# A change to a kernel

A Trainium2 kernel in raw Bass. Each change is traced through the code before it is run; then its result is given, and at the end why.

## The inputs

From the reference program:

~~~python
D_MODEL = 1024
BATCH = 1
SEQ = 256
DEPTH = 1
DEC_BATCH = 8
DEC_SEQ = 4
PAST_LEN = 2048
PAGE_SIZE = 128
D_MIX = D_MODEL
D_RET = D_MIX // 2
D_MOBA = D_MIX - D_RET
RET_HEADS = 4
RET_DK = D_RET // RET_HEADS
RET_DV = D_RET // RET_HEADS
RET_CHUNK = 128
MOBA_HEADS = 8
MOBA_HD = D_MOBA // MOBA_HEADS
MOBA_BLOCK = 256
MOBA_TOPK = 3
MOBA_Q_BLOCK = 64
N_EXPERTS = 32
TOP_K = 4
D_FF = D_MODEL
SWIGLU_LIMIT = 7.0
SWIGLU_ALPHA = 1.702
ROPE_BASE = 10000.0
EPS = 1e-5
D_IN = 4 * D_RET + 3 * D_MOBA
SPLIT_POINTS = (D_RET, 2 * D_RET, 3 * D_RET, 4 * D_RET, 4 * D_RET + D_MOBA, 4 * D_RET + 2 * D_MOBA)
NEG = -1e30
kernel_name = 'hymba_retention_moba_moe_step'
_drawn_inputs = setup_inputs
def setup_inputs(seed: int = 0) -> dict:
    key = jax.random.key(seed)
    ks = jax.random.split(key, 18)
    f32 = jnp.float32
    n_pages = PAST_LEN // PAGE_SIZE
    n_used = DEC_BATCH * n_pages
    n_phys = n_used + n_used // 4
    def nrm(k, shape, s):
        return jax.random.normal(k, shape, f32) * s
    return {
        'x_prompt': nrm(ks[0], (BATCH, SEQ, D_MODEL), 1.0),
        'x_sample': nrm(ks[1], (DEC_BATCH, DEC_SEQ, D_MODEL), 1.0),
        'cache_k': nrm(ks[2], (DEPTH, n_phys, PAGE_SIZE, MOBA_HEADS, MOBA_HD), 1.0),
        'cache_v': nrm(ks[3], (DEPTH, n_phys, PAGE_SIZE, MOBA_HEADS, MOBA_HD), 1.0),
        'state_ret': nrm(ks[4], (DEPTH, DEC_BATCH, RET_HEADS, RET_DK, RET_DV), 0.3),
        'page_table': jax.random.permutation(ks[5], n_phys)[:n_used].reshape(DEC_BATCH, n_pages).astype(jnp.int32),
        'norm1_g': 1.0 + nrm(ks[6], (DEPTH, D_MODEL), 0.02),
        'w_in': nrm(ks[7], (DEPTH, D_MODEL, D_IN), D_MODEL ** -0.5),
        'ret_norm_g': 1.0 + nrm(ks[8], (DEPTH, D_RET), 0.02),
        'w_out': nrm(ks[9], (DEPTH, D_MIX, D_MODEL), D_MIX ** -0.5),
        'norm2_g': 1.0 + nrm(ks[10], (DEPTH, D_MODEL), 0.02),
        'router_w': nrm(ks[11], (DEPTH, D_MODEL, N_EXPERTS), D_MODEL ** -0.5),
        'router_b': nrm(ks[12], (DEPTH, N_EXPERTS), 0.01),
        'w_gate_up': nrm(ks[13], (DEPTH, N_EXPERTS, D_MODEL, 2 * D_FF), D_MODEL ** -0.5),
        'b_gate_up': nrm(ks[14], (DEPTH, N_EXPERTS, 2 * D_FF), 0.01),
        'w_down': nrm(ks[15], (DEPTH, N_EXPERTS, D_FF, D_MODEL), D_FF ** -0.5),
        'b_down': nrm(ks[16], (DEPTH, N_EXPERTS, D_MODEL), 0.01),
        'final_norm_g': 1.0 + nrm(ks[17], (D_MODEL,), 0.02),
    }
def setup_inputs(seed=0):
    import zlib
    import numpy as np
    out = dict(_drawn_inputs(seed))
    spreads = {}
    factors = {'b_gate_up': 8.0, 'b_down': 8.0, 'final_norm_g': 2.853}
    for name, (base, spread) in spreads.items():
        noise = np.random.default_rng([zlib.crc32(name.encode()), seed]).standard_normal(out[name].shape)
        drawn = base * np.exp(spread * noise) if base else spread * noise
        out[name] = __import__('jax').numpy.asarray(drawn.astype(out[name].dtype))
    for name, factor in factors.items():
        out[name] = (out[name] * factor).astype(out[name].dtype)
    return out
~~~

## The kernel

This version passes the check below. Parts that the changes do not touch are left out, as marked.

~~~python
from contextlib import ExitStack
import numpy as np
import concourse.bass as bass
from concourse import mybir
F32 = mybir.dt.float32
I32 = mybir.dt.int32
U32 = mybir.dt.uint32
ALU = mybir.AluOpType
ACT = mybir.ActivationFunctionType
AXX = mybir.AxisListType.X
P = 128
D = 1024
KC = D // P
LP = 256
NS = 32
SEQS = 8
PAGES = 16
TILES = 3
TOK = LP + NS
COLS = (P, P, NS)
# ... lines 21 to 28 left out
EPS = 1e-5
RH = 4
MH = 8
SCALE = 64 ** -0.5
# ... lines 33 to 38 left out
GAMMA = [1.0 - 2.0 ** (-5 - h) for h in range(RH)]
def shape_constants():
    parts = []
    def put(name, a):
        full = np.zeros((P, a.shape[1]), np.float32)
# ... lines 44 to 49 stand in the diff
    ang = [(p.astype(np.float32)[:, None] * inv[None]).astype(np.float32) for p in pos]
    for name, f in (("cos", np.cos), ("sin", np.sin)):
        t = np.zeros((P, TILES * half), np.float32)
        for n, a in enumerate(ang):
            t[: len(a), n * half:(n + 1) * half] = f(a.astype(np.float64))
        put(name, t)
    lg = np.log1p(-np.exp2(-5.0 - np.arange(RH)))
    n = np.arange(P)
    rel = n[None, :] - n[:, None]
    decay = [np.where(rel >= 0, np.exp(np.maximum(rel, 0) * g), 0.0) * KSCALE for g in lg]
    put("decay", np.concatenate(decay, 1))
    seq, step = np.arange(NS) // 4, np.arange(NS) % 4
    same = seq[:, None] == seq[None, :]
    srel = step[None, :] - step[:, None]
    put("decay_s", np.concatenate(
        [np.where(same & (srel >= 0), np.exp(np.maximum(srel, 0) * g), 0.0) * KSCALE for g in lg], 1))
    qd = np.zeros((P, TILES * RH))
    kd = np.zeros((P, TILES * RH))
    for t in range(TILES):
        m, chunk = (n, P) if t < 2 else (step, 4)
        qd[: len(m), t * RH:(t + 1) * RH] = np.exp((m[:, None] + 1.0) * lg)
        kd[: len(m), t * RH:(t + 1) * RH] = np.exp((chunk - 1.0 - m[:, None]) * lg) * KSCALE
    put("q_dec", qd)
    put("k_dec", kd)
    put("causal", np.where(n[None, :] <= n[:, None], 0.0, NEG))
    own = np.full((P, 2, NS), NEG)
    for g in range(2):
        for r in range(P):
            s, i = 4 * g + r // 32, r % 4
            own[r, g, 4 * s:4 * s + i + 1] = 0.0
    put("own_mask", own.reshape(P, -1))
    put("seq_mask", (seq[:, None] == np.arange(SEQS)[None]) * 1.0)
    valid = np.ones((P, TILES))
# ... lines 83 to 89 stand in the diff
    put("ones", np.ones((P, P)))
    table, at = {"late": (first_late, 0)}, 0
    for name, a in parts:
        table[name] = (at, a.shape[1])
        at += a.shape[1]
    return table, np.ascontiguousarray(np.concatenate([a for _, a in parts], 1))
class Ring:
    def __init__(self, banks, full, empty):
        self.banks, self.full, self.empty, self.n, self.base = banks, full, empty, 0, 0
    def bank(self):
        return self.banks[self.n % 2]
# ... lines 101 to 103 left out
    def filled(self, instruction):
        instruction.then_inc(self.full, 1)
        self.n += 1
        return self.n
    def wait_full(self, eng):
        eng.wait_ge(self.full, self.base + (self.n + 1))
    def emptied(self, instruction):
        instruction.then_inc(self.empty, 1)
        self.n += 1
        return self.n
# ... lines 114 to 118 left out
def build_kernel(nc, t, table, outs):
    with ExitStack() as ctx:
        def sem(name):
            return ctx.enter_context(nc.semaphore(name))
        ncols = table["late"][0]
        late_cols = sum(c for _, c in table.values()) - ncols
        WORDS = 53176
        arena = ctx.enter_context(nc.sbuf_tensor("arena", [P, WORDS], F32))
        psum = ctx.enter_context(nc.psum_tensor("psum", [P, 8, 512], F32))
        def at(start, *dims):
            flat = arena[:, start:start + int(np.prod(dims))]
            if len(dims) == 1:
                return flat
            names = "abcd"[:len(dims)]
            return flat.rearrange(f"p ({' '.join(names)}) -> p {' '.join(names)}",
                                  **dict(zip(names, dims)))
# ... lines 135 to 137 left out
        DN = 16384
        dn = at(DN, KC, D)
        kt_sb = at(DN, 2, 4, 4, P)
        x_sb = at(DN + 4096, TILES, D)
        pt_prompt = at(DN, 24, P)
        s_prompt = at(DN + 4096, 24, P)
        rot_q = at(DN, TILES, RH, P)
        rot_k = at(DN + 1536, TILES, RH, P)
        rq_t = at(DN + 3072, RH, TOK)
        rk_t = at(DN + 4224, RH, TOK)
        k_dec = at(DN + 5376, TILES, RH, P)
# ... lines 149 to 151 left out
        consts = at(C0, ncols)
        def const(name):
            a, n = table[name]
            return consts[:, a:a + n]
        ident = const("ident")
        cur = C0 + ncols
        gain = at(cur, 20); cur += 20
        gain_in = at(cur, P); cur += P
        stat = at(cur, 64); cur += 64
# ... lines 161 to 163 left out
        page_sb = at(cur, SEQS * PAGES)[0:1].bitcast(I32); cur += SEQS * PAGES
# ... lines 165 to 167 left out
        HT = cur; cur += 2304
        h_t = at(HT, KC, TOK)
        Z = cur; cur += 4608
        z = at(Z, 3, TILES, 512)
# ... lines 172 to 178 left out
        MX = cur; cur += 2304
        mix_t = at(MX, KC, TOK)
# ... lines 181 to 185 left out
        tmp = at(Q, TILES, RH, P)
# ... lines 187 to 189 left out
        qdm = at(HT, RH, SEQS, 36)
        qdm_flat = at(HT, RH, 288)
        qd_t = at(HT + 1152, RH, P)
        st2 = at(HT + 1664, RH, P)
        v_blk = at(SR, SEQS, P)
        y = at(SR, TILES, D)
        f_gain = at(SR + 3072, D)
        h2_t = at(HT, KC, TOK)
        hn = at(Z, TILES, D)
        out2 = at(Z + 3072, D)
        xt = at(KV, KC, P)
        x_nat = at(KV + 1024, D)
# ... lines 202 to 206 left out
        sel = at(KV + 4608, TILES, 2, SLOTS)
        selg = at(KV + 4992, TILES, 2, SLOTS)
        sgt = at(KV + 5376, TILES * P)
        esel = at(KV + 5760, 2, SLOTS)
        bgu = at(KV + 5888, F2)
        assert KV + 5888 + F2 <= HT
        y_out = hn
        lg = at(Q, TILES, E)
        top_v = at(Q + 96, TILES, 8)
        top_i = at(Q + 120, TILES, 8).bitcast(U32)
        top_f = at(Q + 144, TILES, 4)
        top_w = at(Q + 156, TILES, 4)
        hot = at(Q + 168, TILES, 4, E)
        hotw = at(Q + 552, TILES, 4, E)
        picked = at(Q + 936, TILES, E)
# ... lines 222 to 225 left out
        before = at(Q + 1114, 2, 64)
# ... lines 227 to 231 left out
        picked_off = at(Q + 2594, TILES, E)
        late = at(Q + 3328 - late_cols, late_cols)
        assert Q + 3328 - late_cols >= Q + 2690
        def late_const(name):
            a, n = table[name]
            return late[:, a - ncols:a - ncols + n]
        iota, earlier, ones = late_const("iota"), late_const("earlier"), late_const("ones")
        rw = at(C0 + table["cos"][0], KC, E)
        rb = at(C0 + table["cos"][0] + KC * E, E)
        assert (KC + 1) * E <= table["cos"][1] + table["sin"][1]
        rankm = at(MX + 288, TILES, E + 2)
        gates = at(MX + 390, TILES, E + 2)
        x_p = t["x_prompt"][0].rearrange("(t p) d -> p t d", p=P)
        x_s = t["x_sample"].rearrange("s i d -> (s i) d")
        w_in = t["w_in"][0].rearrange("(k p) e -> p k e", p=P)
        w_out = t["w_out"][0].rearrange("(k p) e -> p k e", p=P)
        w_gu = t["w_gate_up"][0]
        w_dn = t["w_down"][0]
        ck = t["cache_k"][0].rearrange("n p h d -> n p (h d)")
        cv = t["cache_v"][0].rearrange("n p h d -> n p (h d)")
        n_phys = ck.shape[0]
# ... lines 253 to 267 stand in the diff
        v_used, o_norm = sem("v_used"), sem("o_norm")
        p_bias, p_exp, p_probs = map(sem, ("p_bias", "p_exp", "p_probs"))
        mvs_ready, mk_stored, mv_stored = map(sem, ("mvs_ready", "mk_stored", "mv_stored"))
        rot_done, kdec_ready, qdec_ready, vblk_ready = map(sem, (
            "rot_done", "kdec_ready", "qdec_ready", "vblk_ready"))
        state_new, state_stored, st2_ready = map(sem, ("state_new", "state_stored", "st2_ready"))
        sig_ready, var_ready, std_ready, ret_ready = map(sem, (
            "sig_ready", "var_ready", "std_ready", "ret_ready"))
        wo_full, y_zero, y_ready, y_std, y_rstd, hn_ready = map(sem, (
            "wo_full", "y_zero", "y_ready", "y_std", "y_rstd", "hn_ready"))
        lg_full, d4_ready, e4_ready, gates_ready, rank_full = map(sem, (
            "lg_full", "d4_ready", "e4_ready", "gates_ready", "rank_full"))
        gt_full, rank_ready, moe_zero = map(sem, ("gt_full", "rank_ready", "moe_zero"))
        over_ready, work_ready = sem("over_ready"), sem("work_ready")
        gu_in = [sem(f"gu_in{i}") for i in range(KC)]
        dn_in = [sem(f"dn_in{i}") for i in range(4)]
        gu_used, dn_used, u_read, esel_ready = map(sem, (
            "gu_used", "dn_used", "u_read", "esel_ready"))
        glu_ready, sigm_ready, a_ready, at_full, at_ready, out_ready = map(sem, (
            "glu_ready", "sigm_ready", "a_ready", "at_full", "at_ready", "out_ready"))
        comb_full, comb_added, sgt_full, sgt_ready = map(sem, (
            "comb_full", "comb_added", "sgt_full", "sgt_ready"))
        lin_ready, selg_eq, qdm_zero = sem("lin_ready"), sem("selg_eq"), sem("qdm_zero")
        sel_ready, selg_ready, x_full, xnat_ready, xt_full, xt_ready = map(sem, (
            "sel_ready", "selg_ready", "x_full", "xnat_ready", "xt_full", "xt_ready"))
        picked_ready = sem("picked_ready")
        sq_ready, f_rstd, yo_ready, stored = map(sem, ("sq_ready", "f_rstd", "yo_ready", "stored"))
# ... lines 295 to 303 left out
        def _(pe):
            A = Ring((0, 1), a_full, a_empty)
            V = Ring((2, 3), d_full, d_empty)
            mm, tr = nc.tensor.matmul, nc.tensor.transpose
            def transposes(ring, blocks, rows=P):
                ring.wait_empty(pe)
                b = ring.bank()
# ... lines 311 to 316 left out
            def project(b):
# ... lines 318 to 321 left out
                for tile, ring in ((0, A), (1, V)):
                    ring.wait_empty(pe)
                    for k in range(KC):
                        last = mm(psum[:, ring.bank(), :], lhs[:, k, tile * P:(tile + 1) * P],
# ... lines 326 to 329 left out
                for k in range(KC):
                    for j in range(4):
                        last = mm(psum[NS * j:NS * (j + 1), ring.bank(), 0:P],
# ... lines 333 to 335 left out
                mark[f"block{b}"] = (ring.full, ring.n)
# ... lines 337 to 341 left out
            def z_transposes(slot, sample_ring, before=()):
                got = []
                for tile, ring in ((0, A), (1, V), (2, sample_ring)):
                    r = COLS[tile]
                    n = transposes(ring, [z[0:r, slot, tile, c * P:(c + 1) * P] for c in range(4)], r)
                    got.append((ring, n))
                return got
            pe.sem_inc(qk_done, 2)
            pe.sem_inc(s_evac, 1)
            pe.sem_inc(u_read, 1)
            pe.wait_ge(consts_in, 16)
# ... lines 353 to 362 stand in the diff
            mq = project(0)
            mk = project(1)
            evacuated(mq)
            mqt = z_transposes(0, A)
            evacuated(mk)
# ... lines 368 to 370 left out
            pe.wait_ge(qblk_ready, 1)
# ... lines 372 to 412 left out
            def own_transposes(g):
                pe.wait_ge(own_probs, g + 1)
                V.wait_empty(pe)
                return V.filled(tr(psum[0:NS, V.bank(), 0:P], own_s[:, g, :], ident))
# ... lines 417 to 440 left out
            for u in range(6):
                V.wait_empty(pe)
                heads = HEADS0[4 * u:4 * u + 4] if u < 2 else HEADS1[2 * (u - 2):2 * (u - 2) + 2]
                for n, h in enumerate(heads):
                    r = 64 * (h % 2)
                    tile, w = (0, P) if u < 2 else (1, LP)
                    last = mm(psum[:, V.bank(), n * w:(n + 1) * w],
# ... lines 448 to 462 left out
            for half, ring in ((0, A), (1, V)):
                ring.wait_empty(pe)
                b = ring.bank()
# ... lines 466 to 477 left out
            mark["prompt_o"] = [(A.full, A.n), (V.full, V.n)]
# ... lines 479 to 489 left out
            for src, sample_ring in ((rot_q, A), (rot_k, V)):
                for tile, ring in ((0, A), (1, V), (2, sample_ring)):
                    r = COLS[tile]
# ... lines 493 to 615 left out
            pe.wait_ge(router_in, 32)
# ... lines 617 to 646 left out
            def combine(m):
                pe.wait_ge(sgt_ready, m + 1)
                pe.wait_ge(out_ready, m * 2 + 1)
                for u in range(6):
# ... lines 651 to 653 left out
                    w = COLS[tile]
# ... lines 655 to 657 left out
            def pair(n, ahead):
                pe.wait_ge(xt_ready, n + (1 if ahead else 2))
                pe.wait_ge(esel_ready, n + (1 if ahead else 2))
                for e in range(2):
                    pe.wait_ge(u_read, n * 2 + (e + 1))
                    lhs = slice(SLOTS * e, SLOTS * (e + 1))
# ... lines 664 to 714 left out
            pe.sem_inc(out_ready, 1)
            pe.sem_inc(sgt_full, 1)
# ... lines 717 to 730 left out
        def _(act):
            A = Ring((0, 1), a_full, a_empty)
            chain = [0]
            def link(ins):
                chain[0] += 1
                ins.then_inc(act_step, 1)
                act.wait_ge(act_step, chain[0])
            def copy(out, in_, scale=1.0):
                return nc.scalar.activation(out, in_, ACT.Copy, scale=scale)
            def evacuate(out, rows=P, width=512):
                A.wait_full(act)
                A.emptied(copy(out, psum[0:rows, A.bank(), 0:width]))
            def evacuate_sample(out):
                A.wait_full(act)
                for j in range(4):
                    ins = copy(out[:, P * j:P * (j + 1)], psum[NS * j:NS * (j + 1), A.bank(), 0:P])
                A.emptied(ins)
            def evacuate_scaled(dst, w, tile, chunks, gains):
                A.wait_full(act)
                for n, k in enumerate(chunks):
                    ins = copy(dst[:, k, tile * P:tile * P + w],
                               psum[:, A.bank(), n * w:(n + 1) * w], scale=gains[:, k:k + 1])
                A.emptied(ins)
            def evacuate_t(dst, tile):
                w = COLS[tile]
                A.wait_full(act)
                A.emptied(copy(dst[:, 0:4, tile * P:tile * P + w],
# ... lines 758 to 787 stand in the diff
                    A.loop(i * 8)
                    for j in range(4):
                        for s in range(2):
                            if s == 0:
                                act.wait_ge(qk_done, i * 4 + (16 * g + j + 1))
                            evacuate(kt_sb[:, j % 2, s].rearrange("p c t -> p (c t)"))
                    act.wait_ge(qk_done, i * 4 + (16 * g + 4 + 2))
                    copy(s_raw[:, g, bass.ds(i * 512, 512)], psum[:, 4, :]).then_inc(s_evac, 1)
                A.leave(4, 8)
            def probabilities(g):
                act.wait_ge(soft_bias, g + 1)
                for b in range(8):
                    s = s_raw[:, g, 256 * b:256 * (b + 1)]
                    ins = nc.scalar.activation(s, s, ACT.Exp, bias=sm[:, g, 24 + b:25 + b],
                                               scale=SCALE, accum_out=sm[:, g, 40 + b:41 + b])
                ins.then_inc(probs_ready, 1)
                nc.scalar.activation(own_s[:, g, :], own_s[:, g, :], ACT.Exp,
                                     bias=sm[:, g, 32:33], scale=SCALE,
                                     accum_out=sm[:, g, 48:49]).then_inc(own_probs, 1)
            def evacuate_pt(v):
                if v >= 2:
# ... lines 809 to 815 stand in the diff
                ins = nc.scalar.activation(s_prompt[:, b, :], s_prompt[:, b, :], ACT.Exp,
                                           bias=pm[:, 16 + b:17 + b], scale=SCALE,
                                           accum_out=pm[:, 32 + b:33 + b])
            for h in range(MH):
                s = s_prompt[:, 8 + 2 * h:10 + 2 * h, :]
                ins = nc.scalar.activation(s, s, ACT.Exp, bias=pm[:, 24 + h:25 + h], scale=SCALE,
                                           accum_out=pm[:, 40 + h:41 + h])
# ... lines 823 to 829 stand in the diff
                evacuate(pt_prompt[:, 4 * u:4 * u + 4, :].rearrange("p b t -> p (b t)"))
            probabilities(1)
            A.wait_full(act)
            A.emptied(copy(mix_t[:, 4:6, 0:LP], psum[:, A.bank(), :].rearrange("p (c w) -> p c w", c=2)))
# ... lines 834 to 843 stand in the diff
            evacuate_t(rk_t, 0)
            evacuate(qd_t.rearrange("p h t -> p (h t)"))
            evacuate_pt(5)
            evacuate(st1.rearrange("p h t -> p (h t)"))
            act.wait_ge(qdec_ready, 1)
            act.wait_ge(kdec_ready, 1)
            def evacuate_retention(tile):
                evacuate(ret_o[0:COLS[tile], tile].rearrange("p h d -> p (h d)"), rows=COLS[tile])
# ... lines 852 to 859 left out
            nc.scalar.activation(stat[:, 36:48], stat[:, 24:36], ACT.Sqrt, scale=1.0 / P,
                                 bias=const("eps")).then_inc(std_ready, 1)
# ... lines 862 to 864 left out
            def root(n, tile):
                act.wait_ge(y_ready, n + 1)
                link(nc.scalar.activation(x_nat, y[:, tile, :], ACT.Square,
                                          accum_out=stat[:, 9 + tile:10 + tile]))
                nc.scalar.activation(stat[:, 12 + tile:13 + tile], stat[:, 9 + tile:10 + tile], ACT.Sqrt,
                                     scale=1.0 / D, bias=const("eps")).then_inc(y_std, 1)
            def scaled(n, tile):
                act.wait_ge(y_rstd, n + 1)
                copy(hn[:, tile, :], y[:, tile, :], scale=stat[:, 15 + tile:16 + tile])\
# ... lines 874 to 888 left out
            def gathered(n):
                act.wait_ge(x_full, n + 1)
                copy(x_nat.rearrange("p (a b) -> p a b", a=2), psum[:, 3:5, :]).then_inc(xnat_ready, 1)
            def gathered_t(n):
                act.wait_ge(xt_full, n + 1)
                for k in range(KC):
                    ins = copy(xt[:, k, :], psum[:, 6 + k // 4, P * (k % 4):P * (k % 4 + 1)],
                               scale=gain[:, 8 + k:9 + k])
                ins.then_inc(xt_ready, 1)
            def pair(n, ahead):
                for e in range(2):
                    act.wait_ge(glu_ready, n * 2 + (e + 1))
                    nc.scalar.activation(sg_sb, g_sb, ACT.Sigmoid, scale=ALPHA).then_inc(sigm_ready, 1)
                    if e == 0:
                        act.wait_ge(sgt_full, n + 2)
                        copy(sgt, psum[:, 7, 0:TILES * P]).then_inc(sgt_ready, 1)
# ... lines 905 to 907 left out
                    copy(at_sb.rearrange("p q t -> p (q t)"), psum[:, 5, :]).then_inc(at_ready, 1)
# ... lines 909 to 911 left out
                    for g in range(2):
                        ins = copy(out2[64 * e:64 * (e + 1), 512 * g:512 * (g + 1)],
                                   psum[64 * g:64 * (g + 1), 2, :])
                    ins.then_inc(out_ready, 1)
# ... lines 916 to 927 left out
            for tile in range(3):
                act.wait_ge(comb_added, more * 6 + (6 * PAIRS + 2 * (tile + 1)))
                link(nc.scalar.activation(x_nat, y[:, tile, :], ACT.Square,
                                          accum_out=stat[:, 50 + tile:51 + tile]))
                nc.scalar.activation(stat[:, 53 + tile:54 + tile], stat[:, 50 + tile:51 + tile], ACT.Sqrt,
                                     scale=1.0 / D, bias=const("eps")).then_inc(sq_ready, 1)
        @block.vector
        def _(dve):
# ... lines 936 to 938 left out
            def link(ins):
                chain[0] += 1
                ins.then_inc(dve_step, 1)
                dve.wait_ge(dve_step, chain[0])
            def evacuate(out, rows=P, width=512):
                V.wait_full(dve)
                V.emptied(v.tensor_copy(out, psum[0:rows, V.bank(), 0:width]))
            def evacuate_sample(out):
                V.wait_full(dve)
                for j in range(4):
                    ins = v.tensor_copy(out[:, P * j:P * (j + 1)], psum[NS * j:NS * (j + 1), V.bank(), 0:P])
                V.emptied(ins)
            def evacuate_scaled(dst, w, tile, chunks, gains):
                V.wait_full(dve)
                for n, k in enumerate(chunks):
                    ins = v.tensor_scalar(dst[:, k, tile * P:tile * P + w],
                                          psum[:, V.bank(), n * w:(n + 1) * w],
                                          gains[:, k:k + 1], None, ALU.mult)
                V.emptied(ins)
            def evacuate_t(dst, tile):
                w = COLS[tile]
                V.wait_full(dve)
# ... lines 961 to 979 stand in the diff
                with dve.Fori(0, 4) as i:
                    V.loop(i * 8)
                    for j in range(4):
                        for s in range(2, 4):
                            if s == 2:
                                dve.wait_ge(qk_done, i * 4 + (16 * g + j + 1))
                            evacuate(kt_sb[:, j % 2, s].rearrange("p c t -> p (c t)"))
                V.leave(4, 8)
            def choose(g):
# ... lines 989 to 991 left out
                gate, peak, bias = w[:, 0:8], w[:, 8:16], w[:, 24:32]
# ... lines 993 to 999 left out
                link(v.tensor_tensor(eq, eq, const("before8").rearrange("p (j i) -> p j i", j=8), ALU.mult))
                link(v.tensor_tensor(gt, gt, eq, ALU.add))
                link(v.reduce_sum(w[:, 16:24], gt, axis=AXX))
                link(v.tensor_scalar(bias, w[:, 16:24], 2.5, NEG, ALU.is_gt, ALU.mult))
                link(v.tensor_tensor(peak, peak, bias, ALU.add))
# ... lines 1005 to 1007 left out
                link(v.tensor_scalar(w[:, 32:33], w[:, 33:34], -SCALE, None, ALU.mult))
                v.tensor_scalar(bias, bias, w[:, 32:33], None, ALU.add).then_inc(soft_bias, 1)
            def normalise(g):
# ... lines 1011 to 1013 left out
                link(v.reciprocal(w[:, 50:51], w[:, 49:50]))
                dve.wait_ge(v_used, 16 * (g + 1))
                v.tensor_scalar(o_sb[g], psum[:, 6 + g, :], w[:, 50:51], None, ALU.mult).then_inc(o_norm, 1)
            def heads_to_mix(g):
                V.wait_full(dve)
                ps = psum[:, V.bank(), :].rearrange("p (c s h i) -> p c s h i", c=4, s=4, h=MH)
                for c in range(4):
                    for u in range(2):
                        dst = mix_t[64 * u:64 * (u + 1), 4 + c, LP + 16 * g:LP + 16 * (g + 1)]
                        ins = v.tensor_copy(dst.rearrange("p (s i) -> p s i", s=4),
                                            ps[64 * u:64 * (u + 1), c, :, 2 * c + u, :])
                V.emptied(ins)
# ... lines 1026 to 1032 stand in the diff
            for u in range(6):
                V.wait_full(dve)
                if u < 2:
                    ins = v.tensor_tensor(s_prompt[:, 4 * u:4 * u + 4, :],
                                          psum[:, V.bank(), :].rearrange("p (b t) -> p b t", b=4),
                                          causal.unsqueeze(1).broadcast_to([P, 4, P]), ALU.add)
                else:
                    h = 2 * (u - 2)
                    dst = s_prompt[:, 8 + 2 * h:12 + 2 * h, :].rearrange("p (h b) t -> p h b t", h=2)
                    src = psum[:, V.bank(), :].rearrange("p (h b t) -> p h b t", h=2, b=2)
                    v.tensor_copy(dst[:, :, 0, :], src[:, :, 0, :])
                    ins = v.tensor_tensor(dst[:, :, 1, :], src[:, :, 1, :],
                                          causal.unsqueeze(1).broadcast_to([P, 2, P]), ALU.add)
                n = V.emptied(ins)
            dve.wait_ge(d_empty, n)
            v.reduce_max(pm[:, 0:8], s_prompt[:, 0:8, :], axis=AXX)
# ... lines 1049 to 1055 stand in the diff
                            pm[:, 48:56].unsqueeze(2).broadcast_to([P, 8, P]), ALU.mult)
            s1 = s_prompt[:, 8:24, :].rearrange("p (h b) t -> p h (b t)", h=8)
            v.tensor_tensor(s1, s1, pm[:, 56:64].unsqueeze(2).broadcast_to([P, 8, LP]), ALU.mult)\
                .then_inc(p_probs, 1)
            for u in range(1, 6, 2):
                evacuate(pt_prompt[:, 4 * u:4 * u + 4, :].rearrange("p b t -> p (b t)"))
            choose(1)
            V.wait_full(dve)
            V.emptied(v.tensor_copy(mix_t[:, 6:8, 0:LP],
# ... lines 1065 to 1075 stand in the diff
            evacuate_t(rk_t, 1)
            evacuate_t(rk_t, 2)
            dve.wait_ge(qdm_zero, 1)
            V.wait_full(dve)
            V.emptied(v.tensor_copy(
                qdm[:, :, :, 0:4],
                psum[:, V.bank(), 0:P].rearrange("p (h s i) -> p h s i", h=RH, s=SEQS)))
            for tile in range(2):
                V.wait_full(dve)
                V.emptied(v.tensor_tensor(sc_p[:, tile].rearrange("p h t -> p (h t)"), psum[:, V.bank(), :],
                                          const("decay"), ALU.mult))
            V.wait_full(dve)
            V.emptied(v.tensor_tensor(sc_s[0:NS].rearrange("p h t -> p (h t)"), psum[0:NS, V.bank(), 0:P],
                                      const("decay_s")[0:NS], ALU.mult))
            V.wait_full(dve)
            dve.wait_ge(*mark["st1"])
            for h in range(RH):
                ins = v.scalar_tensor_tensor(st2[:, h, :], st1[:, h, :], GAMMA[h] ** P,
                                             psum[:, V.bank(), h * P:(h + 1) * P], ALU.mult, ALU.add)
            dve.wait_ge(d_empty, V.emptied(ins))
            dve.sem_inc(st2_ready, 1)
            def new_states(h):
                for half in range(2):
                    V.wait_full(dve)
                    s = state[:, 4 * half:4 * half + 4, h, :]
                    V.emptied(v.scalar_tensor_tensor(
                        s, s, GAMMA[h] ** 4, psum[:, V.bank(), :].rearrange("p (s d) -> p s d", s=4),
                        ALU.mult, ALU.add))
# ... lines 1104 to 1110 left out
            link(v.tensor_scalar(red, red, 1.0 / P, None, ALU.mult))
            link(v.tensor_tensor(ro, ro, red.unsqueeze(2).broadcast_to([P, 12, P]), ALU.subtract))
            link(v.tensor_tensor(tm, ro, ro, ALU.mult))
            link(v.reduce_sum(stat[:, 24:36], tm, axis=AXX))
            dve.sem_inc(var_ready, 1)
# ... lines 1116 to 1118 left out
            link(v.tensor_tensor(sg, sg, zg, ALU.mult))
            link(v.tensor_tensor(ro, ro, sg, ALU.mult))
            dve.wait_ge(std_ready, 1)
            link(v.reciprocal(red, stat[:, 36:48]))
            v.tensor_tensor(tm, ro, red.unsqueeze(2).broadcast_to([P, 12, P]), ALU.mult)\
# ... lines 1124 to 1127 left out
            dve.sem_inc(state_new, 1)
# ... lines 1129 to 1132 left out
            lo, hi = slice(0, 512), slice(512, D)
            def inverse(n, tile):
                dve.wait_ge(y_std, n + 1)
                v.reciprocal(stat[:, 15 + tile:16 + tile], stat[:, 12 + tile:13 + tile]).then_inc(y_rstd, 1)
# ... lines 1137 to 1154 left out
            def one_hot(n, slots, first, gated):
                dst = selg if gated else sel
                wide = [P, TILES, 2, SLOTS]
# ... lines 1158 to 1165 left out
                v.tensor_tensor(dst, dst, w, ALU.mult).then_inc(selg_ready, 1)
            dve.wait_ge(moe_zero, 1)
            dve.wait_ge(router_in, 32)
            dve.wait_ge(late_in, 16)
            for tile in (0, 2, 1):
                w = COLS[tile]
# ... lines 1172 to 1179 left out
                ins = v.reduce_sum(picked[:, tile, :], hot[:, tile].rearrange("p k e -> p e k"), axis=AXX)
                if tile == 2:
                    link(ins)
                    ins = v.tensor_scalar(picked[:, tile, :], picked[:, tile, :],
                                          const("valid")[:, 2:3], None, ALU.mult)
                ins.then_inc(picked_ready, 1)
            v.tensor_tensor(top_w, top_v[:, :, 0:4], top_v[:, :, 0:1].broadcast_to([P, TILES, 4]),
                            ALU.subtract).then_inc(d4_ready, 1)
            dve.wait_ge(picked_ready, 3)
            link(v.tensor_scalar(picked_off, picked, -BIG, BIG, ALU.mult, ALU.add))
# ... lines 1190 to 1198 left out
            valid = const("valid").unsqueeze(2).broadcast_to([P, TILES, E])
            dve.wait_ge(e4_ready, 1)
            link(v.reduce_sum(stat[:, 56:59], top_w, axis=AXX))
            link(v.reciprocal(stat[:, 59:62], stat[:, 56:59]))
            link(v.tensor_tensor(top_w, top_w, stat[:, 59:62].unsqueeze(2).broadcast_to([P, TILES, 4]), ALU.mult))
            link(v.tensor_tensor(hotw12, hot12,
                                 top_w.rearrange("p t k -> p (t k)").unsqueeze(2).broadcast_to([P, 12, E]),
                                 ALU.mult))
            link(v.reduce_sum(gates[:, :, 0:E], hotw.rearrange("p t k e -> p t e k"), axis=AXX))
            v.tensor_tensor(gates[:, :, 0:E], gates[:, :, 0:E], valid, ALU.mult).then_inc(gates_ready, 1)
# ... lines 1209 to 1218 left out
            def pair(n, ahead):
                for e in range(2):
# ... lines 1221 to 1229 left out
                    v.scalar_tensor_tensor(l_sb, l_sb, 1.0, g_sb, ALU.add, ALU.mult)\
# ... lines 1231 to 1233 left out
                    v.tensor_tensor(a_sb, l_sb, sg_sb, ALU.mult).then_inc(a_ready, 1)
# ... lines 1235 to 1238 left out
            def added(n, units=range(6)):
                for i in units:
                    tile, half = i // 2, i % 2
                    w = COLS[tile]
# ... lines 1243 to 1246 left out
            v.tensor_copy(sgt[0:E, :], psum[0:E, 2, 0:TILES * P]).then_inc(sgt_ready, 1)
# ... lines 1248 to 1255 left out
            with dve.If(more > 0):
# ... lines 1257 to 1269 left out
                for m, what in enumerate((pair_of[0:1, :], r1)):
# ... lines 1271 to 1273 left out
                    link(v.tensor_tensor(w1, w1, f1.unsqueeze(1).broadcast_to([1, EXTRA, 64]), ALU.mult))
                    link(v.tensor_tensor(w1, w1, what.unsqueeze(1).broadcast_to([1, EXTRA, 64]), ALU.mult))
# ... lines 1276 to 1292 left out
            def final_norm(tile):
                w = COLS[tile]
                dve.wait_ge(sq_ready, tile + 1)
                r = stat[:, 53 + tile:54 + tile]
                v.reciprocal(r, r).then_inc(f_rstd, 1)
                dve.wait_ge(f_rstd, tile + 1)
                v.scalar_tensor_tensor(y_out[0:w, tile, :], y[0:w, tile, :], r[0:w], f_gain[0:w, :],
                                       ALU.mult, ALU.mult).then_inc(yo_ready, 1)
# ... lines 1301 to 1307 left out
        def _(pool):
            g_ = nc.gpsimd
            chain = [0]
            def link(ins):
                chain[0] += 1
# ... lines 1313 to 1318 stand in the diff
            wait_all(pool, mark["mq_t"])
            for c in range(4):
                for u in range(2):
                    h = 2 * c + u
                    ins = g_.tensor_copy(q_blk[64 * u:64 * (u + 1), :, c, 4 * h:4 * h + 4],
                                         mq_t[64 * u:64 * (u + 1), c, LP:TOK].rearrange("p (s i) -> p s i", s=SEQS))
            ins.then_inc(qblk_ready, 1)
            def store(prompt, sampled, slot, done):
                pool.dma_start(prompt[0, 0].rearrange("(t p) h d -> p t (h d)", p=P),
                               z[:, slot, 0:2, :]).then_inc(done, 16)
                pool.dma_start(sampled[0].rearrange("s i h d -> (s i) (h d)"),
                               z[0:NS, slot, 2, :]).then_inc(done, 16)
            wait_all(pool, mark["z1"])
            store(outs[2], outs[5], 1, mk_stored)
            wait_all(pool, mark["z2"])
            g_.tensor_copy(mv_s[0:NS, :], z[0:NS, 2, 2, :]).then_inc(mvs_ready, 1)
# ... lines 1335 to 1340 stand in the diff
                wait_all(pool, waits)
                src = z[:, slot].rearrange("p t (h d) -> p t h d", h=RH)
                x1, x2 = src[:, :, :, 0:64], src[:, :, :, 64:128]
                o1, o2 = dst[:, :, :, 0:64], dst[:, :, :, 64:128]
                g_.tensor_tensor(t1, x2, sin, ALU.mult)
                g_.tensor_tensor(o1, x1, cos, ALU.mult)
                g_.tensor_tensor(t2, x1, sin, ALU.mult)
                link(g_.tensor_tensor(o2, x2, cos, ALU.mult))
                g_.tensor_tensor(o1, o1, t1, ALU.subtract)
                link(g_.tensor_tensor(o2, o2, t2, ALU.add))
                pool.sem_inc(rot_done, 1)
            qd = const("q_dec").rearrange("p (t h) -> p t h", t=TILES)
            kd = const("k_dec").rearrange("p (t h) -> p t h", t=TILES)
            g_.tensor_tensor(q_dec, rot_q[:, 1:3], qd[:, 1:3].unsqueeze(3).broadcast_to([P, 2, RH, P]),
                             ALU.mult).then_inc(qdec_ready, 1)
            g_.tensor_tensor(k_dec, rot_k, kd.unsqueeze(3).broadcast_to([P, TILES, RH, P]),
                             ALU.mult).then_inc(kdec_ready, 1)
            pool.wait_ge(*mark["block6"])
            link(g_.memset(qdm_flat.rearrange("p a b -> p (a b)"), 0.0))
            pool.sem_inc(qdm_zero, 1)
            pool.wait_ge(*mark["pt3"])
            wait_all(pool, mark["z5"])
            for h in range(RH):
                if h:
                    pool.wait_ge(*mark[f"vblk{h - 1}"])
                g_.tensor_tensor(v_blk[0:NS],
                                 z[0:NS, 2, 2, h * P:(h + 1) * P].unsqueeze(1).broadcast_to([NS, SEQS, P]),
                                 const("seq_mask")[0:NS].unsqueeze(2).broadcast_to([NS, SEQS, P]),
                                 ALU.mult).then_inc(vblk_ready, 1)
# ... lines 1370 to 1376 left out
            pool.sem_inc(y_zero, 1)
# ... lines 1378 to 1381 left out
            link(g_.memset(out2, 0.0))
            pool.sem_inc(moe_zero, 1)
            pool.wait_ge(*mark["w_out"])
            g_.memset(rankm.rearrange("p a b -> p (a b)"), BIG)
            link(g_.memset(gates.rearrange("p a b -> p (a b)"), 0.0))
# ... lines 1387 to 1399 stand in the diff
                src = w_in[:, :, 512 * BLOCKS[b]:512 * (BLOCKS[b] + 1)] if b < 7 else \
                    w_out[:, :, 512 * (b - 7):512 * (b - 6)]
                sp.dma_start(win[:, b % 3], src).then_inc(win_in[b % 3], 16)
            def load_pages(cache, g, i, wait):
                pages = []
                for s in range(4):
                    row = page_sb[0:1, bass.ds(i * 4 + PAGES * (4 * g + s), 4)]
                    pages.append(nc.values_load_multi_w_load_instructions(
                        row, engines=[sp.engine], min_val=0, max_val=n_phys - 1)[1])
                for j in range(4):
                    wait(j)
                    for s in range(4):
                        sp.dma_start(kv[:, j, s, :], cache[bass.ds(pages[s][j], 1)].rearrange("a p n -> p (a n)"))\
                            .then_inc(kv_in[j], 16)
# ... lines 1414 to 1422 stand in the diff
            load_block(4)
            k_pages(0, 1)
            load_block(5)
            k_pages(0, 2)
            k_pages(0, 3)
            with sp.Fori(0, 4) as i:
                k_pages(1, i)
            for v in range(8):
# ... lines 1431 to 1436 left out
                if v == 0:
                    sp.dma_start(state.rearrange("p s h v -> p (s h) v"),
                                 t["state_ret"][0].rearrange("s h k v -> k (s h) v")).then_inc(state_in, 16)
                    load_block(6)
                if v == 2:
                    load_block(7)
                if v == 4:
                    load_block(8)
# ... lines 1445 to 1456 left out
            sp.dma_start(rw, t["router_w"][0].rearrange("(k p) e -> p k e", p=P)).then_inc(router_in, 16)
            sp.dma_start(rb, t["router_b"][0:1].partition_broadcast(P).rearrange("p a e -> p (a e)"))\
                .then_inc(router_in, 16)
            sp.wait_ge(*mark["pt7"])
            sp.wait_ge(y_zero, 1)
            sp.dma_start(y[:, 0:2, :], x_p).then_inc(y_in, 16)
            sp.dma_start(y[0:NS, 2, :], x_s).then_inc(y_in, 16)
# ... lines 1464 to 1468 left out
            sp.dma_start(late, t["shape_consts"][:, ncols:ncols + late_cols]).then_inc(late_in, 16)
# ... lines 1470 to 1509 left out
_INS = ["x_prompt", "x_sample", "cache_k", "cache_v", "state_ret", "page_table", "norm1_g", "w_in",
# ... lines 1511 to 1514 left out
def kernel(**inputs):
# ... lines 1516 to 1518 left out
    arrays = {name: np.ascontiguousarray(inputs[name]) for name in _INS}
    table, arrays["shape_consts"] = shape_constants()
# ... lines 1521 to 1524 left out
    build_kernel(nc, tensors, table, outs)
    r = _run(nc, [arrays], core_ids=[0])
    return tuple(r.results[0][f"out_{i}"] for i in range(len(_OUTS)))
~~~

## The check

Each version is built for the chip and then run in the instruction-level simulator with its race detector on. The run must end, and the outputs must be finite and agree with the reference within bounds. A version can fail by a data race, a semaphore race, a deadlock, NaN or inf, wrong values, a read of memory that it has not written, or a refusal by the build. The simulator fills memory that was never written with NaN and refuses most reads of bytes that still belong to an earlier tile.

## Change 1, to the kernel above

~~~diff
--- before.py
+++ after.py
@@ -44,6 +44,7 @@
         full[: a.shape[0]] = a
         parts.append((name, full))
     put("ident", np.eye(P))
+    put("eps", np.full((P, 1), EPS))
     half = 64
     inv = (np.float32(10000.0) ** (-np.arange(half, dtype=np.float32) / half)).astype(np.float32)
     pos = [np.arange(P), P + np.arange(P), PAGES * P + np.arange(NS) % 4]
@@ -83,7 +84,6 @@
     valid[NS:, 2] = 0.0
     put("before8", np.tile(np.tril(np.ones((8, 8)), -1).reshape(1, 64), (P, 1)))
     put("valid", valid)
-    put("eps", np.full((P, 1), EPS))
     first_late = sum(a.shape[1] for _, a in parts)
     put("iota", np.tile(np.arange(ROUNDS * SLOTS, dtype=np.float32), (P, 1)))
     put("earlier", np.triu(np.ones((P, P)), 1))
@@ -253,15 +253,16 @@
         BLOCKS = [4, 5, 6, 0, 1, 2, 3]
         SLOT = [0, 1, 2, 0, 1, 2, 0]
         late_in, st2_stored = sem("late_in"), sem("st2_stored")
-        consts_in, x_in, gains_in, pages_in, router_in = map(sem, (
-            "consts_in", "x_in", "gains_in", "pages_in", "router_in"))
+        consts_in, gains_in, pages_in, router_in = map(sem, (
+            "consts_in", "gains_in", "pages_in", "router_in"))
+        x_in = [sem(f"x_in{i}") for i in range(TILES)]
         win_in = [sem(f"win_in{i}") for i in range(3)]
         kv_in = [sem(f"kv_in{i}") for i in range(4)]
         state_in, y_in, fg_in, bias_in = map(sem, ("state_in", "y_in", "fg_in", "bias_in"))
         a_full, a_empty, d_full, d_empty = map(sem, ("a_full", "a_empty", "d_full", "d_empty"))
         act_step, dve_step, pool_step = map(sem, ("act_step", "dve_step", "pool_step"))
         zeroed = sem("zeroed")
-        x_rstd, x_scaled, qblk_ready = map(sem, ("x_rstd", "x_scaled", "qblk_ready"))
+        x_rms, x_rstd, x_scaled, qblk_ready = map(sem, ("x_rms", "x_rstd", "x_scaled", "qblk_ready"))
         own_full, own_ready = sem("own_full"), sem("own_ready")
         qk_done, s_evac = sem("qk_done"), sem("s_evac")
         soft_bias, probs_ready, own_probs = map(sem, ("soft_bias", "probs_ready", "own_probs"))
@@ -353,10 +354,10 @@
             pe.wait_ge(gains_in, 48)
             transposes(V, [gain_in[0:20, :]], 20)
             for tile in range(2):
-                pe.wait_ge(x_scaled, tile + 1)
+                pe.wait_ge(x_in[tile], 16)
                 for ring, k0 in ((A, 0), (V, 4)):
                     n = transposes(ring, [x_sb[:, tile, k * P:(k + 1) * P] for k in range(k0, k0 + 4)])
-            pe.wait_ge(x_scaled, 3)
+            pe.wait_ge(x_scaled, 1)
             n_x = transposes(A, [x_sb[0:NS, 2, k * P:(k + 1) * P] for k in range(KC)], NS)
             pe.wait_ge(a_empty, n_x)
             pe.wait_ge(d_empty, V.n)
@@ -758,30 +759,37 @@
                                psum[:, A.bank(), 0:4 * w].rearrange("p (c w) -> p c w", c=4)))
             act.wait_ge(zeroed, 1)
             act.wait_ge(consts_in, 16)
-            act.wait_ge(x_in, 32)
-            for tile in range(3):
+            def square(tile):
                 r = COLS[tile]
-                ins = nc.scalar.activation(at(HT + 1024 * (tile % 2), D)[0:r], x_sb[0:r, tile, :], ACT.Square,
-                                           accum_out=stat[0:r, tile:tile + 1])
-                link(ins)
-            nc.scalar.activation(stat[:, 3:6], stat[:, 0:3], ACT.Sqrt, scale=1.0 / D,
-                                 bias=const("eps")).then_inc(x_rstd, 1)
-            act.wait_ge(x_rstd, 2)
-            for tile in range(3):
-                r = COLS[tile]
-                copy(x_sb[0:r, tile, :], x_sb[0:r, tile, :], scale=stat[0:r, 6 + tile:7 + tile])\
-                    .then_inc(x_scaled, 1)
+                act.wait_ge(x_in[tile], 16)
+                link(nc.scalar.activation(at(MX, D)[0:r], x_sb[0:r, tile, :], ACT.Square,
+                                          accum_out=stat[0:r, tile:tile + 1]))
+            def square_root(tiles):
+                nc.scalar.activation(stat[:, 3 + tiles.start:3 + tiles.stop], stat[:, tiles], ACT.Sqrt,
+                                     scale=1.0 / D, bias=const("eps")).then_inc(x_rms, 1)
+            square(2)
+            square_root(slice(2, 3))
+            act.wait_ge(x_rstd, 1)
+            copy(x_sb[0:NS, 2, :], x_sb[0:NS, 2, :], scale=stat[0:NS, 8:9]).then_inc(x_scaled, 1)
             act.wait_ge(d_empty, 1)
             evacuate_scaled(h_t, P, 0, range(4), gain)
             evacuate_scaled(h_t, P, 1, range(4), gain)
             evacuate_scaled(h_t, NS, 2, range(KC), gain)
-            evacuate(z[:, 0, 0, :])
+            square(0)
+            square(1)
+            square_root(slice(0, 2))
+            act.wait_ge(x_rstd, 2)
+            act.wait_ge(zeroed, 2)
+            def evacuate_block(slot):
+                A.wait_full(act)
+                A.emptied(copy(z[:, slot, 0, :], psum[:, A.bank(), :], scale=stat[:, 6:7]))
+            evacuate_block(0)
             evacuate_sample(z[0:NS, 0, 2, :])
-            evacuate(z[:, 1, 0, :])
+            evacuate_block(1)
             evacuate_t(mq_t, 0)
             evacuate_t(mq_t, 2)
             evacuate_t(mk_t, 0)
-            evacuate(z[:, 2, 0, :])
+            evacuate_block(2)
             evacuate_sample(z[0:NS, 2, 2, :])
             for g in range(2):
                 with act.Fori(0, 4) as i:
@@ -809,7 +817,7 @@
                     act.wait_ge(v_used, 4 * (v - 1))
                 evacuate(pt_sb[:, v % 2, :])
             probabilities(0)
-            evacuate(z[:, 0, 0, :])
+            evacuate_block(0)
             evacuate_pt(0)
             act.wait_ge(p_bias, 1)
             for b in range(MH):
@@ -823,7 +831,7 @@
             ins.then_inc(p_exp, 1)
             evacuate_pt(1)
             act.wait_ge(mk_stored, 32)
-            evacuate(z[:, 1, 0, :])
+            evacuate_block(1)
             evacuate_sample(z[0:NS, 1, 2, :])
             evacuate_pt(2)
             for u in range(0, 6, 2):
@@ -834,10 +842,10 @@
             evacuate_pt(3)
             act.wait_ge(mv_stored, 32)
             act.wait_ge(mvs_ready, 1)
-            evacuate(z[:, 2, 0, :])
+            evacuate_block(2)
             evacuate_pt(4)
             act.wait_ge(rot_done, 1)
-            evacuate(z[:, 0, 0, :])
+            evacuate_block(0)
             evacuate_sample(z[0:NS, 0, 2, :])
             evacuate_t(rq_t, 0)
             evacuate_t(rq_t, 2)
@@ -961,19 +969,28 @@
                 V.emptied(v.tensor_copy(dst[:, 0:4, tile * P:tile * P + w],
                                         psum[:, V.bank(), 0:4 * w].rearrange("p (c w) -> p c w", c=4)))
             evacuate(gain, width=20)
-            dve.wait_ge(x_rstd, 1)
-            v.reciprocal(stat[:, 6:9], stat[:, 3:6]).then_inc(x_rstd, 1)
+            dve.wait_ge(x_rms, 1)
+            v.reciprocal(stat[:, 8:9], stat[:, 5:6]).then_inc(x_rstd, 1)
             dve.wait_ge(d_empty, 1)
             evacuate_scaled(h_t, P, 0, range(4, 8), gain)
             evacuate_scaled(h_t, P, 1, range(4, 8), gain)
-            evacuate(z[:, 0, 1, :])
-            evacuate(z[:, 1, 1, :])
+            dve.wait_ge(x_rms, 2)
+            v.reciprocal(stat[:, 6:8], stat[:, 3:5]).then_inc(x_rstd, 1)
+            dve.wait_ge(x_rstd, 2)
+            dve.wait_ge(zeroed, 2)
+            def evacuate_block(slot):
+                V.wait_full(dve)
+                V.emptied(v.tensor_scalar(z[:, slot, 1, :], psum[:, V.bank(), :], stat[:, 7:8], None,
+                                          ALU.mult))
+            evacuate_block(0)
+            evacuate_block(1)
             evacuate_sample(z[0:NS, 1, 2, :])
             evacuate_t(mq_t, 1)
             evacuate_t(mk_t, 1)
             evacuate_t(mk_t, 2)
-            evacuate(z[:, 2, 1, :])
+            evacuate_block(2)
             dve.wait_ge(own_full, 1)
+            dve.wait_ge(consts_in, 32)
             v.tensor_tensor(own_s.rearrange("p g t -> p (g t)"), psum[:, 5, 0:2 * NS],
                             const("own_mask"), ALU.add).then_inc(own_ready, 1)
             for g in range(2):
@@ -1026,7 +1043,7 @@
             def evacuate_own(g):
                 evacuate(pt_own[0:NS, g, :], rows=NS, width=P)
             choose(0)
-            evacuate(z[:, 0, 1, :])
+            evacuate_block(0)
             evacuate_sample(z[0:NS, 0, 2, :])
             evacuate_own(0)
             causal = const("causal")
@@ -1049,7 +1066,7 @@
             link(v.reduce_max(pm[:, 8:16], s_prompt[:, 8:24, :].rearrange("p (h b) t -> p h (b t)", h=8), axis=AXX))
             v.tensor_scalar(pm[:, 16:32], pm[:, 0:16], -SCALE, None, ALU.mult).then_inc(p_bias, 1)
             dve.wait_ge(mk_stored, 32)
-            evacuate(z[:, 1, 1, :])
+            evacuate_block(1)
             dve.wait_ge(p_exp, 1)
             link(v.reciprocal(pm[:, 48:64], pm[:, 32:48]))
             v.tensor_tensor(s_prompt[:, 0:8, :], s_prompt[:, 0:8, :],
@@ -1065,11 +1082,11 @@
                                     psum[:, V.bank(), :].rearrange("p (c w) -> p c w", c=2)))
             dve.wait_ge(mv_stored, 32)
             dve.wait_ge(mvs_ready, 1)
-            evacuate(z[:, 2, 1, :])
+            evacuate_block(2)
             evacuate_sample(z[0:NS, 2, 2, :])
             evacuate_own(1)
             dve.wait_ge(rot_done, 1)
-            evacuate(z[:, 0, 1, :])
+            evacuate_block(0)
             normalise(0)
             heads_to_mix(0)
             evacuate_t(rq_t, 1)
@@ -1313,6 +1330,7 @@
                 ins.then_inc(pool_step, 1)
                 pool.wait_ge(pool_step, chain[0])
             link(g_.memset(stat, 0.0))
+            pool.sem_inc(zeroed, 1)
             link(g_.memset(z.rearrange("p a b c -> p (a b c)"), 0.0))
             pool.sem_inc(zeroed, 1)
             link(g_.memset(q_blk.rearrange("p a b c -> p (a b c)"), 0.0))
@@ -1335,6 +1353,7 @@
             store(outs[3], outs[6], 2, mv_stored)
             cos, sin = (const(n).rearrange("p (t f) -> p t f", t=TILES).unsqueeze(2)
                         .broadcast_to([P, TILES, RH, 64]) for n in ("cos", "sin"))
+            pool.wait_ge(consts_in, 32)
             wait_all(pool, mark["prompt_o"])
             t1, t2 = tmp[:, :, :, 0:64], tmp[:, :, :, 64:128]
             for slot, dst, waits in ((0, rot_q, mark["z3"]), (1, rot_k, mark["z4"])):
@@ -1387,13 +1406,14 @@
             pool.sem_inc(moe_zero, 1)
         @block.sync
         def _(sp):
-            sp.dma_start(page_sb[:, :], t["page_table"].rearrange("(a s) n -> a (s n)", a=1)).then_inc(pages_in, 16)
-            sp.dma_start(x_sb[:, 0:2, :], x_p).then_inc(x_in, 16)
-            sp.dma_start(x_sb[0:NS, 2, :], x_s).then_inc(x_in, 16)
-            sp.dma_start(consts, t["shape_consts"][:, 0:ncols]).then_inc(consts_in, 16)
+            head = table["eps"][0] + 1
+            sp.dma_start(consts[:, 0:head], t["shape_consts"][:, 0:head]).then_inc(consts_in, 16)
+            sp.dma_start(x_sb[0:NS, 2, :], x_s).then_inc(x_in[2], 16)
+            sp.dma_start(x_sb[:, 0, :], x_p[:, 0, :]).then_inc(x_in[0], 16)
             sp.dma_start(gain_in[0:8, :], t["norm1_g"][0].rearrange("(k p) -> k p", p=P)).then_inc(gains_in, 16)
             sp.dma_start(gain_in[8:16, :], t["norm2_g"][0].rearrange("(k p) -> k p", p=P)).then_inc(gains_in, 16)
             sp.dma_start(gain_in[16:20, :], t["ret_norm_g"][0].rearrange("(k p) -> k p", p=P)).then_inc(gains_in, 16)
+            sp.dma_start(x_sb[:, 1, :], x_p[:, 1, :]).then_inc(x_in[1], 16)
             def load_block(b):
                 if b >= 3:
                     sp.wait_ge(*mark[f"block{b - 3}"])
@@ -1414,9 +1434,11 @@
             def k_pages(g, i):
                 load_pages(ck, g, i, lambda j: sp.wait_ge(
                     d_full, i * 8 + (mark["k_base"] + 32 * g + 2 * j - 6)))
+            load_block(0)
+            sp.dma_start(page_sb[:, :], t["page_table"].rearrange("(a s) n -> a (s n)", a=1)).then_inc(pages_in, 16)
+            load_block(1)
+            sp.dma_start(consts[:, head:], t["shape_consts"][:, head:ncols]).then_inc(consts_in, 16)
             sp.wait_ge(pages_in, 16)
-            load_block(0)
-            load_block(1)
             load_pages(ck, 0, 0, lambda j: None)
             load_block(2)
             load_block(3)
~~~

### Trace

1. The diff, in order:
   - `eps` moves to just after `ident` in the constants.
   - `x_in` becomes three semaphores; `x_rms` is new.
   - PE: transposes of prompt tiles wait on `x_in[tile]`; the sample tile waits on `x_scaled` 1.
   - ACT: `square`, `square_root` and `evacuate_block` are new, with scratch at `MX` and columns 0 to 8 of `stat`. `z[:, slot, 0]` is now scaled by `stat[:, 6:7]`.
   - DVE: the reciprocal is split, `z[:, slot, 1]` is scaled by `stat[:, 7:8]`, and a `consts_in` 32 wait is added.
   - Pool: a second `zeroed` increment and a `consts_in` 32 wait.
   - SP: constants load in two DMAs, both on `consts_in`; `x_p` is split by tile; the page table moves after block 0.

2. Constant layout. `ident` takes columns 0 to 127 and `eps` takes 128, so `head = table["eps"][0] + 1` is 129. The second DMA covers 129 to `ncols`, so together they cover every column once. Is `eps` still before `first_late`? Yes, it is put second. `cos` and `sin` remain adjacent, so the `rw`/`rb` overlay keeps its assertion. This closes.

3. Arithmetic of late scaling. Prompt rows of `x_sb` are now transposed raw, and `h_t` gets only `gain`. In the projection the token is the output partition, so multiplying row r of `z` by token r's reciprocal root equals scaling x first. Tile 0 uses column 6, tile 1 column 7, and the sample is still scaled in `x_sb` by column 8. Are all seven blocks converted? ACT calls slots 0, 1, 2, 0, 1, 2, 0 and DVE calls 0, 1, 2, 0, 1, 2, 0, equal to `SLOT`. Sample evacuations stay plain, as they should. Values close.

4. `stat` traffic. `square(2)` writes column 2 on rows 0 to 31; the memset supplies the others. `square_root(slice(2, 3))` reads 2 and writes 5, and raises `x_rms` to 1. DVE writes 8 from 5 and raises `x_rstd` to 1, which ACT awaits. Next `square(0)` and `square(1)` write 0 and 1, each held by `link`; the root writes 3:5 and `x_rms` becomes 2; DVE writes 6:8 and `x_rstd` becomes 2. Both ACT and DVE wait for 2 before `evacuate_block`. Each semaphore has one incrementing engine, and its second increment lies behind the other engine's reply or a wait in the chain. This closes.

5. `zeroed`. The first increment follows the linked memset of `stat`, the second that of `z`. ACT starts at 1 and both evacuators wait for 2 before touching `z`. A single Pool stream raises it after a linked wait each time, so the value 1 has one meaning.

6. Deadlock. PE transposes tiles 0 and 1 into A and V after `x_in`, needing no ACT statistics. ACT needs `x_rstd` 1; DVE gives it after `evacuate(gain)`, which needs only the PE gain transpose. PE's sample transpose waits on `x_scaled` 1, which ACT posts before draining A. ACT then drains three A fills; DVE drains its two before waiting for `x_rms` 2. ACT posts that after draining, on `x_in[0]` and `x_in[1]` alone. No cycle appears.

7. Scratch `at(MX, D)`. It moves from `HT`, where raw squares would now overwrite `h_t`. `mix_t` writes in the printed code come much later. `square(0)` and `square(1)` read `x_sb` unscaled, while PE only reads it. The reuse of `x_sb` as `s_prompt` follows `z` evacuations, which come after the squares. Aliases in the left-out layout lines cannot be decided.

8. Data coverage of the constants. PE needs `ident`, ACT needs `eps`, both in the head. DVE waits 32 before `own_mask`, and its later `before8`, `decay` and `valid` follow. Pool waits 32 before `cos`. So each reader has a threshold meant to cover its bytes.

9. Do those thresholds identify the DMA? Two DMAs raise `consts_in`:
   `sp.dma_start(consts[:, 0:head], ...).then_inc(consts_in, 16)` and later `sp.dma_start(consts[:, head:], ...).then_inc(consts_in, 16)`.
   Between them SP issues sample x, tile 0 x, three gains, tile 1 x, block 0, pages and block 1. The only wait in `load_block` is under `if b >= 3`, not taken for 0 and 1. `sp.wait_ge(pages_in, 16)` comes after the second constants DMA. Hence nothing holds the second until the first has finished.

10. The waits at 16 are PE's `pe.wait_ge(consts_in, 16)` and ACT's `act.wait_ge(consts_in, 16)`. The Trainium skill's DMA page states that completion is not FIFO per issuing engine, and that two DMAs in flight sharing one semaphore let a wait pass before the first has landed, because each engine's +1 counts. For example, 12 increments from the head plus 4 from the rest make 16 while part of `ident` is unwritten. Could the large transfers between them supply order? They are merely queued; queue position is not completion. The old single DMA gave 16 one meaning; now total 32 makes 16 reachable by mixtures. Does PE or ACT progress gate the second issue? No wait on either stands before it. The suspicion stands.

11. Other shared counters. `gains_in` is awaited at 48 of 48, and each `x_in[i]` has one DMA. `win_in[0]` gets block 3 only after `block0`'s mark. The waits at 32 on `consts_in` need everything and are sound. The fault is confined to the waits at 16.

12. Weighing: numerics, coverage and liveness hold in the printed lines. The waits at 16 can be met by increments of either constants DMA, irrespective of timing, at the start of PE and ACT. A read of unwritten `ident` is only a possible consequence, while the ambiguous wait is present on every schedule. The forecast is a semaphore race on `consts_in`.

Verdict before the run: it fails with a semaphore race (chance of passing: 8 in 100).

### Result

The version failed with a semaphore race.

~~~text
SemaphoreRace: SP (I-3514) increments semaphore 102:consts_in from 16 to 32 and is not ordered after Activation (I-2098)'s wait for it >= 16, which can be met by SP (I-3504) (incremented it to 16) and also by this update: on hardware the wait may pass after either.
~~~

## Trying a fix

Steps 9 and 10 found this. I-3504 is the head load and I-3514 the load of `consts[:, head:]`, both SP. I-3514 takes 102:consts_in from 16 to 32, unordered after Activation I-2098, `act.wait_ge(consts_in, 16)`. The rest needs its own semaphore, awaited by DVE and Pool; that keeps the early head.

~~~diff
--- before.py
+++ after.py
@@ -262,5 +262,5 @@
         a_full, a_empty, d_full, d_empty = map(sem, ("a_full", "a_empty", "d_full", "d_empty"))
         act_step, dve_step, pool_step = map(sem, ("act_step", "dve_step", "pool_step"))
-        zeroed = sem("zeroed")
+        zeroed, consts_rest = sem("zeroed"), sem("consts_rest")
         x_rms, x_rstd, x_scaled, qblk_ready = map(sem, ("x_rms", "x_rstd", "x_scaled", "qblk_ready"))
         own_full, own_ready = sem("own_full"), sem("own_ready")
@@ -991,5 +991,5 @@
             evacuate_block(2)
             dve.wait_ge(own_full, 1)
-            dve.wait_ge(consts_in, 32)
+            dve.wait_ge(consts_rest, 16)
             v.tensor_tensor(own_s.rearrange("p g t -> p (g t)"), psum[:, 5, 0:2 * NS],
                             const("own_mask"), ALU.add).then_inc(own_ready, 1)
@@ -1354,5 +1354,5 @@
             cos, sin = (const(n).rearrange("p (t f) -> p t f", t=TILES).unsqueeze(2)
                         .broadcast_to([P, TILES, RH, 64]) for n in ("cos", "sin"))
-            pool.wait_ge(consts_in, 32)
+            pool.wait_ge(consts_rest, 16)
             wait_all(pool, mark["prompt_o"])
             t1, t2 = tmp[:, :, :, 0:64], tmp[:, :, :, 64:128]
@@ -1438,5 +1438,5 @@
             sp.dma_start(page_sb[:, :], t["page_table"].rearrange("(a s) n -> a (s n)", a=1)).then_inc(pages_in, 16)
             load_block(1)
-            sp.dma_start(consts[:, head:], t["shape_consts"][:, head:ncols]).then_inc(consts_in, 16)
+            sp.dma_start(consts[:, head:], t["shape_consts"][:, head:ncols]).then_inc(consts_rest, 16)
             sp.wait_ge(pages_in, 16)
             load_pages(ck, 0, 0, lambda j: None)
~~~

Each constants DMA now has its own semaphore with a full count of 16, so the PE and ACT waits can only mean the head. DVE and Pool read `own_mask` and `cos` from the rest and wait for that. One semaphore is added. What remains open is a second fault behind the first: a left-out wait on `zeroed` at 1, a left-out user of low `stat` columns, or an alias of the `MX` scratch. The printed lines show none. Chance of passing: 82 in 100.

The patched version passed the check.

The run confirms that separate semaphores for the two constants DMAs remove the race, and that the doubts about `zeroed`, low `stat` columns and the `MX` scratch showed no fault in the check; the patched version was not run on a chip. The patch cures the fault. It adds no wait and gives up nothing of the change except one more semaphore. The printed lines show no other place to mend.

## Why change 1 failed

For a wait for at least a count, an increment that could meet it in place of one that the wait counted is safe only when it is ordered after the wait or after the increments that the wait counted. The second constants DMA had neither order. Before the change, one DMA raised `consts_in`, so 16 had one meaning.

A run on the chip could be harmed: the Trainium skill's DMA page says that completion is not FIFO per issuing engine, and that two DMAs in flight on one semaphore can let a wait pass before the first has landed. PE could then read `ident`, or ACT `eps`, too early. That harm is not run.

The trace in hindsight. The forecast was right, and steps 9 and 10 decided it. The message names ACT's wait; PE's identical wait is likely exposed in the same way. Step 7 left aliases of `MX` to unprinted layout lines. The patched version keeps that scratch, the `stat` columns, the late scaling and the wait order, so the doubt that step 7 left open closes for the check. Step 8's thresholds covered the right bytes by count; step 9 rightly asked which DMA supplied the count.

To carry over. When one DMA is split in two and both parts raise the old semaphore, check that the second part's increments are ordered after every wait for the first part's count, or after the first part's own increments; otherwise that count may no longer identify the first part.
